# A change to a kernel

A Trainium2 kernel in raw Bass. Each change is traced through the code before it is run; then its result is given, and at the end why.

## The inputs

From the reference program:

~~~python
D_MODEL = 2048
BATCH = 1
SEQ = 128
DEPTH = 1
DEC_BATCH = 1
DEC_SEQ = 256
PAST_LEN = 128
GRID_W = 64
MIX_W = D_MODEL
ML_HEADS = 4
ML_W = MIX_W // 2
ML_DH = ML_W // ML_HEADS
SSM_W = MIX_W - ML_W
SSM_P = 64
SSM_HEADS = SSM_W // SSM_P
SSM_N = 128
SSM_G = 2
SSM_R = SSM_HEADS // SSM_G
CONV_K = 5
CONV_CH = SSM_W + 2 * SSM_G * SSM_N
D_FF = 256 * ((8 * D_MODEL // 3 + 255) // 256)
CHUNK = 128
N_MOD = 9
EPS = 1e-6
COL_SIZES = (ML_W, ML_W, ML_W, ML_W, 2 * ML_HEADS, 2 * ML_HEADS, SSM_W, CONV_CH, 2 * SSM_HEADS)
COL_SPLITS = tuple(sum(COL_SIZES[:i + 1]) for i in range(len(COL_SIZES) - 1))
IN_W = sum(COL_SIZES)
kernel_name = "hybrid_mlstm_ssd_diffusion_step"
_drawn_inputs = setup_inputs
def setup_inputs(seed: int = 0) -> dict:
    key = jax.random.key(seed)
    ks = jax.random.split(key, 26)
    nrm = lambda k, shape, s: jax.random.normal(k, shape, jnp.float32) * s
    dt0 = jnp.exp(jax.random.uniform(ks[13], (DEPTH, 2, SSM_HEADS), jnp.float32, np.log(1e-3), np.log(1e-1)))
    gate_bias = nrm(ks[12], (DEPTH, 2, 2, ML_HEADS), 0.1)
    gate_bias = gate_bias.at[:, 1].add(jnp.linspace(3.0, 6.0, ML_HEADS, dtype=jnp.float32))
    return {
        'x_prompt': nrm(ks[0], (BATCH, SEQ, D_MODEL), 1.0),
        'x_sample': nrm(ks[1], (DEC_BATCH, DEC_SEQ, D_MODEL), 1.0),
        'state_mlstm_C': nrm(ks[2], (DEC_BATCH, DEPTH, 2, ML_HEADS, ML_DH, ML_DH), 0.5),
        'state_mlstm_n': nrm(ks[3], (DEC_BATCH, DEPTH, 2, ML_HEADS, ML_DH), 0.5),
        'state_mlstm_m': nrm(ks[4], (DEC_BATCH, DEPTH, 2, ML_HEADS), 1.0),
        'state_ssm': nrm(ks[5], (DEC_BATCH, DEPTH, 2, SSM_HEADS, SSM_P, SSM_N), 0.5),
        'c': nrm(ks[6], (DEC_BATCH, D_MODEL), 1.0),
        'c_ctx': nrm(ks[7], (D_MODEL,), 1.0),
        'w_ada': nrm(ks[8], (DEPTH, D_MODEL, N_MOD * D_MODEL), D_MODEL ** -0.5),
        'b_ada': nrm(ks[9], (DEPTH, N_MOD * D_MODEL), 0.02),
        'norm_g': 1.0 + nrm(ks[10], (DEPTH, 6, D_MODEL), 0.05),
        'w_in': nrm(ks[11], (DEPTH, D_MODEL, IN_W), D_MODEL ** -0.5),
        'gate_bias': gate_bias,
        'dt_bias': dt0 + jnp.log(-jnp.expm1(-dt0)),
        'a_log': jnp.log(jax.random.uniform(ks[14], (DEPTH, 2, SSM_HEADS), jnp.float32, 1.0, 16.0)),
        'd_skip': 1.0 + nrm(ks[15], (DEPTH, SSM_HEADS), 0.1),
        'conv_w': nrm(ks[16], (DEPTH, CONV_K, CONV_CH), CONV_K ** -0.5),
        'conv_b': nrm(ks[17], (DEPTH, CONV_CH), 0.02),
        'ml_norm_g': 1.0 + nrm(ks[18], (DEPTH, ML_W), 0.05),
        'ssm_norm_g': 1.0 + nrm(ks[19], (DEPTH, SSM_W), 0.05),
        'w_out': nrm(ks[20], (DEPTH, MIX_W, D_MODEL), MIX_W ** -0.5),
        'ffn_w_gate': nrm(ks[21], (DEPTH, 2, D_MODEL, D_FF), D_MODEL ** -0.5),
        'ffn_w_up': nrm(ks[22], (DEPTH, 2, D_MODEL, D_FF), D_MODEL ** -0.5),
        'ffn_w_down': nrm(ks[23], (DEPTH, 2, D_FF, D_MODEL), D_FF ** -0.5),
    }
def setup_inputs(seed=0):
    import zlib
    import numpy as np
    out = dict(_drawn_inputs(seed))
    spreads = {}
    factors = {}
    for name, (base, spread) in spreads.items():
        noise = np.random.default_rng([zlib.crc32(name.encode()), seed]).standard_normal(out[name].shape)
        drawn = base * np.exp(spread * noise) if base else spread * noise
        out[name] = __import__('jax').numpy.asarray(drawn.astype(out[name].dtype))
    for name, factor in factors.items():
        out[name] = (out[name] * factor).astype(out[name].dtype)
    return out
~~~

## The kernel

This version passes the check below. Parts that the changes do not touch are left out, as marked.

~~~python
from contextlib import ExitStack
import concourse.bass as bass
from concourse import mybir
ALU = mybir.AluOpType
ACT = mybir.ActivationFunctionType
F32 = mybir.dt.float32
F32R = mybir.dt.float32r
P = 128
D = 2048
KT = D // P
TOK_P, TOK_S = 128, 256
TOK = TOK_P + TOK_S
NCH = TOK // P
GROUPS = ((0, TOK_P), (TOK_P, TOK))
D_FF = 256 * ((8 * D // 3 + 255) // 256)
# ... lines 16 to 34 left out
XBC_T = (SSM_W + 2 * SSM_G * SSM_N) // P
PK, PC = 4, 256
PW = PK * PC
NR, NS, AHEAD = 8, 4, 3
U = KT // PK
FFN_IT = D_FF // 512
# ... lines 41 to 49 stand in the diff
UNIT_MIX = UNIT_LOOP + 4 * (FFN_IT - 1)
UNIT_LATE = UNIT_MIX + ADA_PASS + ADA_MIX
# ... lines 52 to 58 stand in the diff
    main, ada = list(main), list(ada)
    assert body.count("m") == len(main) and body.count("a") == len(ada)
    return [(ada if kind == "a" else main).pop(0) for kind in body]
def ada_units(n, strips=None):
    return [("a" if strips is None or k < strips else "b", k, q) for k in range(n) for q in range(U)]
def ffn_pieces(n, part):
    if part == "tail":
        return [("d", 0, q) for q in range(DOWN)]
    main = [(kind, s, q) for kind, s in (("g", 0), ("d", 0), ("u", 0), ("g", 1), ("u", 1)) for q in range(DOWN if kind == "d" else U)]
    if part == "first":
        main = [(kind, 0, q) for q in range(0 if n else U - 1, U) for kind in "gu"] + main[-2 * U if n else -U - 1:]
    if n == 0:
        return spread(main, ada_units(ADA_LEAD, 0) if part == "first" else ada_units(4, 0), LEAD_BODY if part == "first" else LOOP_BODY)
    return spread(main, ada_units(2, 0), EARLY_BODY) if part == "early" else main
def sum_events(n, part):
    events, done = {}, 0
    if n == 0 and part == "loop":
# ... lines 76 to 83 stand in the diff
    return {m: events[m] for m in events if m < done}
WIDE = [(0, 4, 0), (4, 4, 8), (8, 2, 4), (10, 2, 12), (12, 2, 6), (14, 2, 14)]
# ... lines 86 to 93 stand in the diff
    START_ORDER += [("a", v, q)] + [piece for at_, piece in zip(MAIN_EXEC, GROUP_PIECES) if at_ == n]
START_AT = {piece: p for p, piece in enumerate(START_PIECES)}
N_START = len(GROUP_PIECES)
MIX_ADA = [("a", ADA_PASS + k, q) for k in range(ADA_MIX) for q in range(U)]
GATE_PIECES = spread([("x", n, q) for q in range(U) for n in (-1, 0)] + [("x", n, q) for n in range(1, XBC_T // 2) for q in range(U)], MIX_ADA, U * "m" + ADA_MIX * U * "am" + (XBC_T // 2 - ADA_MIX) * U * "m")
PASS_PIECES = [("a", 0, q) for q in range(4 * ADA_PASS)]
GATE_ORDER = PASS_PIECES + GATE_PIECES
GATE_PIECES = GATE_PIECES[:AHEAD] + PASS_PIECES + GATE_PIECES[AHEAD:]
MIX_UNITS = [("z", t, range(U)) for t in range(4)] + [("o", t, range(U)) for t in range(4)]
MIX_UNITS += [(col, h, range(U)) for h in range(HEADS) for col in "qkv"]
# ... lines 104 to 108 left out
SLOTS = [(kind, t, q, u, q == parts[0], q == parts[-1]) for u, (kind, t, parts) in enumerate(MIX_UNITS) for q in parts]
# ... lines 110 to 113 left out
SLOT_PIECES = [slot[:3] for slot in SLOTS]
_PHASES = [[k for k, _, _ in part] for part in (
    START_PIECES, ffn_pieces(0, "first"), (FFN_IT - 1) * ffn_pieces(0, "loop"), ffn_pieces(0, "tail"), GATE_PIECES, SLOT_PIECES,
    ffn_pieces(1, "first"), 4 * ffn_pieces(1, "early"), (FFN_IT - 5) * ffn_pieces(1, "loop"), ffn_pieces(1, "tail"))]
FFN1, LOOP1, TAIL1, P_GATES, P_MIX, FFN2, EARLY2, LOOP2, TAIL2, TOTAL = [
    sum(len(x) for x in _PHASES[:n + 1]) for n in range(len(_PHASES))]
P_PART = [{"first": FFN1, "loop": LOOP1}, {"first": FFN2, "early": EARLY2, "loop": LOOP2}]
GATE_STEPS = [(P_GATES + j, *piece) for j, piece in enumerate(GATE_PIECES)]
KINDS = [k for part in _PHASES for k in part]
MAIN = [p for p, k in enumerate(KINDS) if k not in "ab"]
M_OF = {p: m for m, p in enumerate(MAIN)}
# ... lines 125 to 132 left out
for n, piece in enumerate(START_ORDER):
    N_PE[START_AT[piece]] = n + 1
for n, piece in enumerate(GATE_ORDER):
    N_PE[P_GATES + GATE_PIECES.index(piece)] = N_PE[P_GATES - 1] + n + 1
N_B = counts(lambda p: KINDS[p] == "b")
N_LO = counts(lambda p: p in M_OF)
ROW_ML = (0, 64)
# ... lines 140 to 151 stand in the diff
ROOT_TILE = 10
XBC_ORDER = (4, 5, 0, 1, 2, 3)
UNIT_B, UNIT_C = 0, 1
TOK_UNITS = (0, 2, 3, 4, 5)
GATE_AT = {3: 0, 5: 1, 9: 2, 12: 3, 17: 4}
SSM_STEPS = [(g, c, d, n) for g in range(SSM_G) for n, (c, d) in enumerate(STEPS)]
PAIRS = ((0, 1), (2, 3), (5, 4))
def mix_tasks():
# ... lines 160 to 163 left out
    put(2, "cols")
# ... lines 165 to 171 left out
    for n, (g, c, d, step) in enumerate(SSM_STEPS):
# ... lines 173 to 228 left out
def at(const, i, per):
    return const if i is None else i * per + const
# ... lines 231 to 243 left out
def hybrid_step(nc, A):
    with ExitStack() as ctx:
# ... lines 246 to 250 left out
        xn_hi = sb("xn_hi", [P, KT, TOK], F32R)
        xn_lo = sb("xn_lo", [P, KT, TOK], F32R)
# ... lines 253 to 255 left out
        hid_hi = sb("hid_hi", [P, 4, TOK], F32R)
        hid_lo = sb("hid_lo", [P, 4, TOK], F32R)
# ... lines 258 to 280 left out
        PS = ctx.enter_context(nc.psum_tensor("banks", [P, 8, 512], F32))
        psum = [PS[:, b, :] for b in range(8)]
# ... lines 283 to 313 left out
        cols = am(15.125, 4 * NCH * P).rearrange("p (q c r) -> p q c r", q=4, c=NCH)
# ... lines 315 to 357 left out
        w_hi_ready, w_lo_ready, pe_piece = sem("w_hi_ready"), sem("w_lo_ready"), sem("pe_piece")
# ... lines 359 to 368 left out
        silu_ready, hid_ready = sem("silu_ready"), sem("hid_ready")
        hid_hi_ready, hid_lo_ready = sem("hid_hi_ready"), sem("hid_lo_ready")
# ... lines 371 to 393 left out
        def wait_lo(eng, p, i=None, per=0):
            eng.wait_ge(w_lo_ready, of_piece(N_LO, p, i, per))
        def wait_pe(eng, p, i=None, per=0):
            eng.wait_ge(pe_piece, of_piece(N_PE, p, i, per))
        def wait_raw(eng, p, i=None, per=0):
            eng.wait_ge(raw_loaded[p % NR], at(16 * (p // NR + 1), i, 16 * per // NR))
        def slot(p):
            return M_OF[p] % NS
# ... lines 402 to 404 left out
        def by_tile(w):
# ... lines 406 to 411 left out
        w_down = [by_tile(A["ffn_w_down"][0, n]) for n in range(2)]
# ... lines 413 to 427 left out
        def wait_lo_tiles(eng, stage, tiles):
            eng.wait_ge(xn_lo_even, KT // 2 * stage + (tiles + 1) // 2)
            if tiles > 1:
                eng.wait_ge(xn_lo_odd, KT // 2 * stage + tiles // 2)
        def ssm_before(n):
            return (sum(1 for x in SSM_STEPS[:n] if x[1]), sum(1 for x in SSM_STEPS[:n] if x[3] < N_STATE))
        def step_of(n, part, i):
            pieces = ffn_pieces(n, part)
            return 0 if i is None else len(pieces), [(P_PART[n][part] + j, *piece) for j, piece in enumerate(pieces)]
        def tail_of(n):
            return (TAIL1, TAIL2)[n]
        def ada_unit(n, part, k):
            return {"first": ADA_FIRST, "loop": UNIT_LOOP, "early": UNIT_LATE}[part] + k
        def summed(unit):
            return UNIT_SUMS <= unit < UNIT_MIX or unit >= UNIT_LATE
        def sums_before(unit):
            return unit - UNIT_SUMS - (ADA_PASS + ADA_MIX if unit >= UNIT_LATE else 0)
# ... lines 445 to 447 left out
        def gate_bank(n, part, s):
            return 4 if n == 0 and part == "first" and s else 0
        ADA_SEQ = [v for v, _, _ in WIDE] + [UNIT_MIX] + [UNIT_MIX + ADA_PASS + k for k in range(ADA_MIX)]
        def ada_bank(unit):
            return psum[6 + ADA_SEQ.index(unit) % 2]
# ... lines 453 to 459 stand in the diff
        def token_bank(cc, c):
            return (5, 0, 1)[c] if cc % 2 else 2 + c
        OUT_BLOCKS = [(c, cc) for c in range(NCH) for cc in range(4)]
        OUT_BANKS = (7, 6, 4, 3, 2)
        def unit_end(u):
            return P_MIX + max(j for j, slot in enumerate(SLOTS) if slot[3] == u)
        def unit_banks(u):
            return 0 if u % 2 else 2
        def wait_evicted(eng, u):
# ... lines 469 to 477 left out
            else:
                eng.wait_ge(y_done, Y2_BASE + 2 * OUT_DONE.index(t) + 2)
        FRESH_FIRST = [P_GATES, FFN2]
        assert all(p in M_OF for p in FRESH_FIRST)
        with nc.Block() as block:
            @block.sync
            def _(sp):
                def load(p, src, i=None, per=0, tiles=PK):
                    old = p - NR
                    if old >= 0 and KINDS[old] == "a":
                        wait_pe(sp, old, i, per)
                    elif old >= 0 and KINDS[old] == "b":
                        sp.wait_ge(ada_mac, of_piece(N_B, old, i, per, OPS_PIECE))
                    elif old >= 0:
                        wait_lo(sp, old, i, per)
                    dst = w_raw[:, p % NR, :].rearrange("p (k n) -> p k n", k=tiles)
                    sp.dma_start(dst, src).then_inc(raw_loaded[p % NR], 16)
                def block_of(w, c0, q):
                    return w[:, PK * q:PK * q + PK, bass.ds(c0, PC)]
                def load_rows(p, unit, q, h):
                    n = PK // h
                    load(p, w_ada[:, n * q:n * q + n, PC * unit:PC * (unit + h)], tiles=n)
                def load_wide(p, j, k0, i=None, per=0):
                    src = w_down[1][:, bass.ds(k0 + 2 * (j % 2), 2), 512 * (j // 2):512 * (j // 2) + 512]
                    load(p, src, i, per, 2)
                def ffn_step(n, part, it0, i):
                    per, pieces = step_of(n, part, i)
                    f0 = 0 if i is None else i * 512 + 512 * it0
                    u0 = ada_unit(n, part, 0) if i is None else i * ADA_STEPS[part] + ada_unit(n, part, 0)
                    for p, kind, s, q in pieces:
                        if kind in "ab":
                            src = block_of(w_ada, (u0 + s) * PC, q)
                        elif kind == "d" and n:
                            load_wide(p, q, i * PK + PK * (it0 - 1), i, per)
                            continue
                        elif kind == "d":
                            src = w_down[n][:, bass.ds(i * PK + PK * (it0 - 1), PK), PC * q:PC * q + PC]
                        else:
                            src = block_of(w_gate[n] if kind == "g" else w_up[n], f0 + PC * s, q)
                        load(p, src, i, per)
                def ffn(n):
                    for part, it0, times in FFN_PARTS[n]:
                        if times == 1:
                            ffn_step(n, part, it0, None)
# ... lines 522 to 532 stand in the diff
                        sp.dma_start(x_tok[:, 1:3, :], A["x_sample"][0].rearrange("(c p) n -> p c n", p=P)).then_inc(x_loaded, 16)
                    if kind == "a":
                        load_rows(p, WIDE_OF[v][1], q, WIDE_OF[v][0])
                    else:
                        load(p, block_of(w_gate[0] if kind == "g" else w_up[0], PC * v, q))
                ffn(0)
                sp.wait_ge(gw_ready, 1)
                for p, kind, n, q in GATE_STEPS:
                    if kind == "a":
                        load_rows(p, UNIT_MIX + n, q, ada_wide(UNIT_MIX + n))
                    elif n < 0:
                        load(p, gw_pad[:, PK * q:PK * q + PK, :])
                    else:
                        load(p, block_of(w_in, COL_XBC + PC * XBC_ORDER[n], q))
                column = {"z": COL_Z, "o": COL_O, "q": COL_Q, "k": COL_K, "v": COL_V}
                for j, (kind, t, q, u, first, last) in enumerate(SLOTS):
                    load(P_MIX + j, block_of(w_in, column[kind] + PC * t, q) if kind in column else block_of(w_out, PC * t, q))
# ... lines 550 to 554 left out
                for n, (c, cc) in enumerate(OUT_BLOCKS):
# ... lines 556 to 562 left out
            @block.tensor
            def _(pe):
                def product(out, w, off, hi, lo, start, stop):
                    wh = w_hi[:, w, off:off + P]
                    pe.matmul(out, wh, hi, start=start, stop=False)
                    pe.matmul(out, wh, lo, start=False, stop=False)
# ... lines 569 to 580 stand in the diff
                    n = PK // h
                    wait_raw(pe, p)
                    if q == 0:
                        if unit in (WIDE[0][0], WIDE[1][0]):
                            pe.wait_ge(ada_clear, 1)
                        else:
                            pe.wait_ge(ada_done, ada_free(unit))
                    for s in range(PK):
                        last = pe.matmul(ada_bank(unit)[32 * s:32 * s + 2, 0:PC], cT[:, n * q + s // h, :],
                                         w_raw[:, p % NR, s * PC:s * PC + PC], start=(q == 0), stop=(q == KT // n - 1))
                    last.then_inc(pe_piece, 1)
                def ada_sum_rows(unit, i=None, each=0):
                    if unit == UNIT_LATE:
                        pe.wait_ge(ada_clear, 2)
                    pe.wait_ge(ada_mac, at(OPS_UNIT * (sums_before(unit) + 1), i, OPS_UNIT * each))
                    pe.wait_ge(ada_done, at(unit, i, each))
# ... lines 597 to 601 left out
                def ada_columns(unit, i=None, each=0):
                    h = ada_wide(unit)
                    pe.wait_ge(ada_row_ready, at(unit + h, i, each))
                    if summed(unit):
                        pe.matmul(psum[7][:, PC:PC + 4], ada_row[:, 0:P], idn[:, 0:P:32], start=True, stop=True).then_inc(ada_cols, 1)
                        return
                    for f in range(2):
                        last = pe.matmul(ada_bank(unit)[:, PC + 2 * h * f:PC + 2 * h * f + 2 * h], ada_row[:, P * f:P * f + P], SEL[h],
                                         start=True, stop=True)
                    last.then_inc(ada_cols, h)
# ... lines 612 to 614 left out
                def square_sum(name, k):
                    base, count = SQ[name]
                    pe.wait_ge(sq_ready, base + k + 1)
                    if k == 0 and base:
                        pe.wait_ge(std_ready, SQ_ORDER.index(name))
                    pe.matmul(sum_bank(name)[:, 0:TOK], ones[:, :], sq[:, (base + k) % 2, :], start=(k == 0),
                              stop=(k == KT - 1)).then_inc(ss_mm, 1)
                def added_sum(name):
# ... lines 623 to 625 left out
                    if base:
                        pe.wait_ge(std_ready, SQ_ORDER.index(name))
# ... lines 628 to 642 left out
                for n, (v, q) in enumerate(ADA_PIECES):
                    ada_piece(START_AT["a", v, q], q, v)
                    if pending is not None:
                        ada_columns(pending)
# ... lines 647 to 649 left out
                    if n == U - 1:
# ... lines 651 to 653 left out
                    if n == len(ADA_PIECES) - 1:
                        ada_columns(pending)
                    for at_, (kind, s, part) in zip(MAIN_EXEC, GROUP_PIECES):
                        if at_ == n:
                            pe.wait_ge(xT_ready, KT)
                            pe.wait_ge(x_rows, 1)
                            unit_piece(START_AT[kind, s, part], part, 4 * s if kind == "g" else 2, fresh=0)
# ... lines 661 to 670 left out
                    if t == ROOT_TILE:
                        pe.wait_ge(x_diag, 1)
                        pe.matmul(ROOT_BANK[:, 0:TOK], ones[:, :], x_dia[:, :, :].rearrange("p c t -> p (c t)"), start=True, stop=True).then_inc(x_spread, 1)
                def ffn(n):
                    tiles_before = KT * (FFN_IT * n) + (KT if n else 0)
# ... lines 676 to 683 stand in the diff
                            pe.wait_ge(y_done, at(Y3_BASE + Y3_STEP * it + NCH * (cc - 1), i, Y3_STEP))
                        for c in range(NCH):
                            out = psum[token_bank(cc, c)][:, :]
                            for k in range(2):
                                kk = 2 * half + k
                                hi, lo = hid_hi[:, kk, P * c:P * c + P], hid_lo[:, kk, P * c:P * c + P]
                                wh, wl = w_hi[:, slot(p), 512 * k:512 * k + 512], w_lo[:, slot(p), 512 * k:512 * k + 512]
                                pe.matmul(out, hi, wh, start=(kk == 0), stop=False)
                                pe.matmul(out, lo, wh, start=False, stop=False)
                                last = pe.matmul(out, hi, wl, start=False, stop=(kk == PK - 1))
                        last.then_inc(pe_piece, 1)
                    def down_piece(p, j, it, i=None, part=None):
                        if n:
                            wide_piece(p, j, it, i, part)
                            return
                        wait_lo(pe, p, i, 0 if i is None else len(ffn_pieces(n, part)))
                        if j == 0:
                            pe.wait_ge(hid_lo_ready, at(4 * (FFN_IT * n + it + 1), i, 4))
                        if j >= 2:
                            pe.wait_ge(y_done, at(tiles_before + KT * it + 2 * j - 2, i, KT))
                        for f in range(2):
                            bank = (4 if j % 2 else 2) + f
                            for k in range(PK):
# ... lines 707 to 712 stand in the diff
                        events, done = sum_events(n, part), 0
                        for p, kind, s, q in pieces:
                            if kind == "b":
                                continue
                            read = 4 * (FFN_IT * n + it0) + 2 * s
                            if kind == "g" and q == 0 and read:
                                pe.wait_ge(silu_ready, at(read, i, 4))
                            if kind == "u" and q == 0 and (s or first) and read:
                                pe.wait_ge(hid_ready, at(read, i, 4))
                            if n and q == 0 and not first and (kind, s) in (("u", 0), ("g", 1)):
                                pe.wait_ge(y_done, at(Y3_BASE + Y3_STEP * (it0 - 1) + (Y3_STEP if s else 3 * NCH), i, Y3_STEP))
                            elif kind == "u" and q == 0 and not first and n == 0:
                                pe.wait_ge(y_done, at(tiles_before + KT * (it0 - 1) + (KT if s else KT - 2), i, KT))
                            if kind == "d":
                                down_piece(p, q, it0 - 1, i, part)
                            else:
                                fresh = (2 if n else 0) if first and (kind, s) == ("g", 0) else None
                                unit_piece(p, q, gate_bank(n, part, s) if kind == "g" else 2, i, per, fresh)
                            for what, b in events.get(done, ()):
                                (ada_sum_rows if what == "sums" else ada_columns)(ada_unit(n, part, b), i, ADA_STEPS[part])
                            done += 1
                    for part, it0, times in FFN_PARTS[n]:
                        if times == 1:
                            step(part, it0, None)
# ... lines 737 to 746 stand in the diff
                    for p, kind, n, q in GATE_STEPS:
                        if kind == "a" and n == 0 and q0 <= q < q1:
                            ada_piece(p, q, UNIT_MIX)
                ffn(0)
                pass_pieces(0, NR)
                for k in range(KT):
                    square_sum("x1", k)
                pass_pieces(NR, 4 * ADA_PASS)
                stay_awake(WAKE_PASS)
                def conv_transposes(n):
                    for f in range(2):
                        m = 2 * TOK_UNITS.index(n) + f
# ... lines 759 to 766 left out
                for p, kind, n, q in GATE_STEPS:
                    if kind == "a":
                        if n == 0:
                            continue
                        if n == ADA_PASS and q == 0:
                            ada_columns(UNIT_MIX)
                        ada_piece(p, q, UNIT_MIX + n)
                        if q == U - 1:
                            pending = UNIT_MIX + n
# ... lines 776 to 780 left out
                    unit_piece(p, q, 0 if n % 2 else 2, fresh=1 if n < 0 else None)
                    if pending is not None:
                        ada_columns(pending)
                        pending = None
                    if q == U - 1 and n - 1 in TOK_UNITS:
                        conv_transposes(n - 1)
                def mix_piece(j):
                    kind, t, q, u, first, last = SLOTS[j]
# ... lines 789 to 794 left out
                    if kind in "AFB":
                        pe.wait_ge(mix_lo, 4 * OUT_PARTS.index(q) + 4)
# ... lines 797 to 800 left out
                    ins.then_inc(pe_piece, 1)
# ... lines 802 to 820 left out
                def state(d):
                    pe.wait_ge(sr_loaded, 32)
                    pe.wait_ge(dec_ready, 1)
                    for half in range(2):
                        if d:
                            pe.wait_ge(st_ready, half + 1)
# ... lines 827 to 975 left out
                for n, (c, cc) in enumerate(OUT_BLOCKS):
                    if n >= len(OUT_BANKS):
                        pe.wait_ge(out_ready, n - len(OUT_BANKS) + 1)
                    elif OUT_BANKS[n] < 6:
                        pe.wait_ge(y_done, Y3_BASE + Y3_STEP * FFN_IT - NCH)
# ... lines 981 to 985 left out
            def _(act):
                def split(p, i=None, per=0):
                    first, p = p, ahead(p)
                    if p is not None and first not in FRESH_FIRST:
                        make_hi(p, i, per)
                def make_hi(p, i=None, per=0):
                    wait_raw(act, p, i, per)
                    if M_OF[p] >= NS:
                        wait_pe(act, MAIN[M_OF[p] - NS], i, per)
                    act.activation(w_hi[:, slot(p), :], w_raw[:, p % NR, :], ACT.Copy).then_inc(w_hi_ready, 1)
# ... lines 996 to 1003 left out
                def hi_of(stage, tiles=range(KT)):
                    for k in tiles:
                        act.wait_ge(xt_done, KT * stage + k + 1)
                        for grp, (t0, t1) in enumerate(GROUPS):
                            last = act.activation(xn_hi[:, k, t0:t1] if k % 2 else xt[:, k % 4, t0:t1], xt[:, k % 4, t0:t1], ACT.Identity,
                                                  bias=modT[:, 3 * stage * KT + k, grp:grp + 1])
                        if k % 2 == 0:
                            last.then_inc(hn_ready, 1)
                            act.wait_ge(hn_ready, KT // 2 * stage + k // 2 + 1)
                            last = act.activation(xn_hi[:, k, :], xt[:, k % 4, :], ACT.Copy)
                        last.then_inc(xn_hi_ready, 1)
                def ffn(n):
                    def posts(part, it, s, kind, p_end, i, per):
                        for f in range(2):
                            m = 4 * (FFN_IT * n + it) + 2 * s + f
                            if kind == "g":
                                if f == 0:
                                    wait_pe(act, p_end, i, per)
                                if m >= 2:
                                    act.wait_ge(hid_ready, at(m - 1, i, 4))
                                act.activation(sg[:, f, :], psum[gate_bank(n, part, s) + f][:, 0:TOK], ACT.Silu).then_inc(silu_ready, 1)
                            else:
                                act.wait_ge(hid_ready, at(m + 1, i, 4))
                                act.activation(hid_hi[:, 2 * s + f, :], hidf[:, f, :], ACT.Copy).then_inc(hid_hi_ready, 1)
                    def step(part, it0, i):
                        per, pieces = step_of(n, part, i)
                        for p, kind, s, q in pieces:
                            early = part == "first" and n == 0 and s == 0
                            if kind not in "ab" and not early:
                                split(p, i, per)
# ... lines 1034 to 1040 stand in the diff
                            step(part, it0, None)
                        else:
                            with act.Fori(0, times) as i:
                                step(part, it0, i)
                        if part == "early":
                            act.wait_ge(g_ready, 1)
                            for g in range(2):
                                act.dma_start(g_wait[g].rearrange("(k p) -> p k", p=P), coefG[:, :, g], allow_slow_non_contiguous=True).then_inc(g_stored, 16)
                    name, added = "y1", KT * (FFN_IT - 1)
# ... lines 1050 to 1052 left out
                    for j in range(DOWN):
                        split(tail_of(n) + j)
# ... lines 1055 to 1061 left out
                for n, src in enumerate((A["c_ctx"], A["c"][0])):
                    act.dma_start(vec_rows[KT * n:KT * n + KT, 4, :], src.rearrange("(k p) -> k p", p=P)).then_inc(cond_loaded, 16)
                for n, (rows, block_, src) in enumerate((
# ... lines 1065 to 1124 left out
                for p, kind, n, q in GATE_STEPS:
# ... lines 1126 to 1128 left out
                    if n >= 0 and q == U - 1:
                        for f in range(2):
# ... lines 1131 to 1133 left out
                            else:
                                dst = cvs[:, f, :]
                                if n > 2:
                                    act.wait_ge(conv_tr, 2 * TOK_UNITS.index(n) + f - 1)
# ... lines 1138 to 1199 left out
                def carried_numerators(h, pair):
                    if pair:
                        act.wait_ge(m_int, 2 * h + pair)
                        act.wait_ge(m_h, 3 * h + pair)
                        for s, n in enumerate(PAIRS[pair]):
                            c, d = STEPS[n]
                            row = ROW_ML[d] + h
                            act.activation(ti[:, s, :], psum[6 + s][:, 0:VW], ACT.Copy, scale=cols[:, C_E, c, row:row + 1]).then_inc(m_ti, 1)
# ... lines 1208 to 1226 left out
                def mix_high(part):
# ... lines 1228 to 1234 left out
                    for k in range(4 * part, 4 * part + 4):
                        act.activation(xn_hi[:, k, :], mix_tile(k), ACT.Copy).then_inc(mix_hi, 1)
# ... lines 1237 to 1296 left out
            def _(dve):
# ... lines 1298 to 1314 left out
                def inverse_root(name):
                    dve.wait_ge(std_ready, SQ_ORDER.index(name) + 1)
# ... lines 1317 to 1366 left out
                def ada_rows_out(p, unit):
                    wait_pe(dve, p)
                    if unit:
                        dve.wait_ge(ada_cols, unit)
                    dve.tensor_copy(ada_row[:, :], ada_bank(unit)[:, 0:PC]).then_inc(ada_row_ready, ada_wide(unit))
                def ada_mac_piece(p, q, i, per):
# ... lines 1373 to 1375 left out
                    for k in range(PK):
                        for g in range(2):
                            o = 2 * k + g
                            before = of_piece(N_B, p, None, per, OPS_PIECE) - OPS_PIECE + o - 1
                            if before > 0:
                                dve.wait_ge(ada_mac, of_piece(N_B, p, i, per, OPS_PIECE) - OPS_PIECE + o - 1 if i is not None else before)
# ... lines 1382 to 1389 left out
                def ada_sums_out(unit, i=None, each=0):
                    dve.wait_ge(ada_summed, at(sums_before(unit) + 1, i, each))
                    dve.tensor_copy(ada_row[:, 0:P], psum[7][:, 0:P]).then_inc(ada_row_ready, 1)
                def ada_store(unit, i=None, each=0, t0=None):
                    h = ada_wide(unit)
                    dve.wait_ge(ada_cols, at(unit + h, i, each))
# ... lines 1396 to 1426 left out
                def ffn(n):
                    tiles_before = KT * (FFN_IT * n) + (KT if n else 0)
                    def add_wide(p, j, it, i=None, per=0):
# ... lines 1430 to 1433 left out
                        for c in range(NCH):
                            if it or i is not None:
                                dve.wait_ge(y_done, at(Y3_BASE + Y3_STEP * (it - 1) + NCH * cc + c + 1, i, Y3_STEP))
                            tile = y_tok[:, c, 512 * cc:512 * cc + 512]
                            dve.tensor_tensor(tile, tile, psum[token_bank(cc, c)][:, :], ALU.add).then_inc(y_done, 1)
                    def add_down(p, j, it, i=None, per=0):
                        if n:
                            add_wide(p, j, it, i, per)
                            return
                        wait_pe(dve, p, i, per)
                        for f in range(2):
                            t = 2 * j + f
                            if it or i is not None:
                                before = tiles_before + KT * it + t + 1 - KT
                                if before > 0:
                                    dve.wait_ge(y_done, at(before, i, KT))
                            dve.tensor_tensor(y[:, t, :], y[:, t, :], psum[(4 if j % 2 else 2) + f][:, 0:TOK], ALU.add).then_inc(y_done, 1)
                    def hidden(p_end, it, s, i, per):
                        wait_pe(dve, p_end, i, per)
                        for f in range(2):
                            m = 4 * (FFN_IT * n + it) + 2 * s + f
                            dve.wait_ge(silu_ready, at(m + 1, i, 4))
                            if m >= 2:
                                dve.wait_ge(hid_lo_ready, at(m - 1, i, 4))
                            dve.tensor_tensor(hidf[:, f, :], sg[:, f, :], psum[2 + f][:, 0:TOK], ALU.mult).then_inc(hid_ready, 1)
                    def step(part, it0, i):
                        per, pieces = step_of(n, part, i)
                        events, done = sum_events(n, part), 0
                        for p, kind, s, q in pieces:
# ... lines 1463 to 1465 left out
                            if kind == "d":
                                add_down(p, q, it0 - 1, i, per)
                            if kind == "u" and q == U - 1:
                                hidden(p, it0, s, i, per)
                            for what, b in events.get(done, ()):
                                (ada_sums_out if what == "sums" else ada_store)(ada_unit(n, part, b), i, ADA_STEPS[part])
                            done += 1
                    for part, it0, times in FFN_PARTS[n]:
                        if times == 1:
                            step(part, it0, None)
                            dve.wait_ge(y_zeroed, n + 1)
                        else:
                            with dve.Fori(0, times) as i:
                                step(part, it0, i)
# ... lines 1480 to 1487 stand in the diff
                            continue
                        if j == 0:
                            ada_store(UNIT_MIX - 1)
                        if j == 0:
                            dve.wait_ge(hid_lo_ready, 4 * FFN_IT * (n + 1))
# ... lines 1493 to 1540 left out
                dve.wait_ge(ada_done, UNIT_MIX)
# ... lines 1542 to 1547 left out
                def gate_part(m):
                    if m == 0:
                        wait_pe(dve, next(p for p, *piece in GATE_STEPS if piece == ["x", -1, U - 1]))
# ... lines 1551 to 1664 left out
                def columns():
                    for kind in range(4):
# ... lines 1667 to 1669 left out
                        dve.tensor_copy(cols[:, kind, :, :], psum[4 + kind][:, 0:TOK].rearrange("p (c r) -> p c r", c=NCH)).then_inc(cols_ready, 1)
                    dve.tensor_copy(dbc[:, :], psum[7][:, TOK:TOK + P]).then_inc(dec_ready, 1)
                def state(d):
                    for half in range(2):
                        dve.wait_ge(st_tr, 2 * d + half + 1)
                        dve.tensor_copy(ST[:, d, GRP_W * half:GRP_W * half + GRP_W], psum[6 + half][:, :]).then_inc(st_ready, 1)
# ... lines 1676 to 1685 left out
                def weights(n):
                    g, c, d, step = SSM_STEPS[n]
                    half = seg[:, n % 2, 0:4, :]
                    dve.wait_ge(cb_ready, 2)
                    dve.wait_ge(ss_exp, n + 1)
                    dve.tensor_tensor(half, half, cb_all[:, NCH * g + c, :].unsqueeze(1).broadcast_to((P, 4, P)), ALU.mult).then_inc(ss_wd, 1)
# ... lines 1692 to 1778 left out
                def numerators(h, pair):
                    first, second = [P * c + ROW_ML[d] + h for c, d in (STEPS[n] for n in PAIRS[pair])]
# ... lines 1781 to 1806 left out
                def state_update(h, n):
                    c, d = STEPS[n]
                    row = ROW_ML[d] + h
                    b0 = 6 if n in (1, 2) else 4
                    dve.wait_ge(m_upd, N_STATE * h + n + 1)
                    if c:
                        dve.wait_ge(c_loaded[h % 2], 64 * (h // 2 + 1))
                        dve.scalar_tensor_tensor(out=cst[h % 2][:, d, :, :], in0=cst[h % 2][:, d, :, :], scalar=dbc[:, row:row + 1],
                                                 in1=PS[:, b0:b0 + 2, 0:VW], op0=ALU.mult, op1=ALU.add).then_inc(m_c, 1)
                    else:
                        if h:
                            dve.wait_ge(m_cstored, 64 * h)
                        dve.tensor_copy(c_out[n][:, :, :], PS[:, b0:b0 + 2, 0:VW]).then_inc(m_c, 1)
# ... lines 1820 to 1911 left out
                dve.wait_ge(y_done, KT * (FFN_IT + 1))
# ... lines 1913 to 1924 left out
            def _(pool):
                own = Tally(pool, pool_step)
                link = own.link
                def split(p, i=None, per=0):
                    first, p = p, ahead(p)
                    if p is not None and first not in FRESH_FIRST:
                        make_lo(p, i, per)
                def make_lo(p, i=None, per=0):
                    pool.wait_ge(w_hi_ready, of_piece(N_HI, p, i, per))
                    pool.tensor_tensor(w_lo[:, slot(p), :], w_raw[:, p % NR, :], w_hi[:, slot(p), :].bitcast(F32),
                                       ALU.subtract).then_inc(w_lo_ready, 1)
                def even_low(stage, tiles=range(0, KT, 2)):
                    for k in tiles:
                        pool.wait_ge(xn_hi_ready, KT * stage + k + 1)
                        pool.tensor_tensor(xn_lo[:, k, :], xt[:, k % 4, :], xn_hi[:, k, :].bitcast(F32), ALU.subtract).then_inc(xn_lo_even, 1)
# ... lines 1940 to 1943 left out
                def ffn(n):
                    def hid_lo_part(it, s, i):
                        for f in range(2):
                            m = 4 * (FFN_IT * n + it) + 2 * s + f
                            pool.wait_ge(hid_hi_ready, at(m + 1, i, 4))
                            pool.tensor_tensor(hid_lo[:, 2 * s + f, :], hidf[:, f, :], hid_hi[:, 2 * s + f, :].bitcast(F32),
                                               ALU.subtract).then_inc(hid_lo_ready, 1)
                    def step(part, it0, i):
                        per, pieces = step_of(n, part, i)
                        for p, kind, s, q in pieces:
                            early = part == "first" and n == 0 and s == 0
                            if kind not in "ab" and not early:
                                split(p, i, per)
                            if n and part == "first" and (kind, s) == ("g", 1):
                                last = pool.memset(y[:, 4 * q:4 * q + 4, :], 0.0)
                                if q == U - 1:
                                    last.then_inc(y_zeroed, 1)
# ... lines 1961 to 1967 stand in the diff
                            step(part, it0, None)
                        else:
                            with pool.Fori(0, times) as i:
                                step(part, it0, i)
                    for j in range(DOWN):
                        split(tail_of(n) + j)
# ... lines 1974 to 2001 left out
                for kind, k in PREPARE:
                    if kind == "t":
                        even_low(0, (2 * k,))
                    else:
                        make_lo(MAIN[k])
# ... lines 2007 to 2043 left out
                def weights(n):
                    g, c, d, step = SSM_STEPS[n]
                    half = seg[:, n % 2, 4:8, :]
                    pool.wait_ge(cb_ready, 2)
                    pool.wait_ge(ss_exp, n + 1)
                    pool.tensor_tensor(half, half, cb_all[:, NCH * g + c, :].unsqueeze(1).broadcast_to((P, 4, P)), ALU.mult).then_inc(ss_wp, 1)
# ... lines 2050 to 2112 left out
~~~

## The check

Each version is built for the chip and then run in the instruction-level simulator with its race detector on. The run must end, and the outputs must be finite and agree with the reference within bounds. A version can fail by a data race, a semaphore race, a deadlock, NaN or inf, wrong values, a read of memory that it has not written, or a refusal by the build. The simulator fills memory that was never written with NaN and refuses most reads of bytes that still belong to an earlier tile. The race detector takes semaphore waits and drains, with what follows from them, as order. Queue order serves between TensorE's matmuls and transposes, except in the row-tile case below; on another engine it does not order a compute instruction's write after an earlier compute instruction's read, whatever the distance. It also counts as data races, when nothing orders them, two engines on one PSUM bank and 32-partition quadrant, reads included; two matmuls from different row tiles of one tiling mode into one bank and quadrant; and two Pool instructions in which different Q7 cores both read or both write the same 16 partitions, the cores being counted from each operand's start partition. A wait on an engine's compute instruction covers its earlier compute instructions. Most reads of SBUF or PSUM bytes last written under another tensor's name are refused, padding included.

## Change 1, to the kernel above

~~~diff
--- before.py
+++ after.py
@@ -41,9 +41,9 @@
 DOWN = D // PC
 ADA_T = N_MOD * KT
 ADA_FIRST = KT
-ADA_LEAD = 2
+ADA_LEAD = 1
 ADA_STEPS = {"first": 0, "loop": 4, "early": 2}
-ADA_PASS, ADA_MIX = 4, 2
+ADA_PASS, ADA_MIX = 4, 3
 FFN_PARTS = [[("first", 0, 1), ("loop", 1, FFN_IT - 1)], [("first", 0, 1), ("early", 1, 4), ("loop", 5, FFN_IT - 5)]]
 UNIT_LOOP = ADA_FIRST + ADA_LEAD
 UNIT_SUMS = ADA_FIRST
@@ -52,7 +52,7 @@
 OPS_PIECE = 2 * PK
 OPS_UNIT = OPS_PIECE * U
 SPREAD_END = "amamamm"
-LEAD_BODY = "mmaaaaam" + SPREAD_END
+LEAD_BODY = "mmam" + SPREAD_END
 LOOP_BODY = "mmmam" + 5 * SPREAD_END
 EARLY_BODY = "mmm" + 4 * "ammam" + 9 * "m"
 def spread(main, ada, body):
@@ -76,8 +76,7 @@
         events[0] = [("cols", -1)]
     for kind, s, q in ffn_pieces(n, part):
         if kind == "b" and q == U - 1:
-            lag = 2 if part == "first" and s == 0 else 1
-            for m, what in ((done + lag, "sums"), (done + lag + 1, "cols")):
+            for m, what in ((done + 1, "sums"), (done + 2, "cols")):
                 events.setdefault(m, []).append((what, s))
         done += kind not in "ab"
     assert all(what == "cols" and m == done for m in events if m >= done for what, _ in events[m])
@@ -86,8 +85,8 @@
 WIDE_OF = {v: (h, c) for v, h, c in WIDE}
 ADA_PIECES = [(v, q) for v, h, _ in WIDE for q in range(4 * h)]
 GROUP_PIECES = [(kind, s, q) for q in range(U - 1) for kind, s in (("g", 0), ("u", 0), ("g", 1))]
-MAIN_LOAD = (32, 36, 40, 44, 48, 52, 55, 57, 59)
-MAIN_EXEC = (37, 41, 45, 49, 53, 57, 60, 63, 63)
+MAIN_LOAD = (28, 33, 37, 42, 46, 50, 54, 57, 59)
+MAIN_EXEC = (36, 39, 43, 47, 51, 55, 59, 63, 63)
 START_PIECES, START_ORDER = [], []
 for n, (v, q) in enumerate(ADA_PIECES):
     START_PIECES += [("a", v, q)] + [piece for at_, piece in zip(MAIN_LOAD, GROUP_PIECES) if at_ == n]
@@ -140,12 +139,13 @@
 ROW_SS = (32, 96)
 SCAN = ((0, 64), (64, 128))
 MASKED = -1e30
-WAKE_Y, WAKE_X, WAKE_PASS = 20, 34, 8
+WAKE_Y, WAKE_X, WAKE_PASS = 20, 34, 24
 STEPS = ((0, 0), (0, 1), (1, 0), (2, 1), (2, 0), (1, 1))
 N_STATE = 4
 FIRST_VISIT = (0, 2, 3)
-PREPARE = [("t", 0), ("w", 0), ("t", 1), ("w", 1), ("t", 2), ("t", 3), ("w", 2), ("w", 3), ("w", 4), ("t", 4), ("t", 5), ("w", 5), ("w", 6), ("w", 7), ("w", 8),
-           ("t", 6), ("w", 9), ("t", 7), ("w", 10)]
+TAIL_ORDER = ((0, 1, 2, 3, 4, 5, 6, 7), (0, 2, 1, 3, 4, 5, 6, 7))
+PREPARE = [("w", 0), ("t", 0), ("t", 1), ("w", 1), ("t", 2), ("t", 3), ("w", 2), ("w", 3), ("w", 4), ("t", 4), ("t", 5), ("w", 5), ("w", 6), ("w", 7), ("w", 8),
+           ("w", 9), ("w", 10), ("t", 6), ("t", 7), ("w", 11), ("w", 12)]
 CLEAR_AT = (2, 3, 6, 7)
 FIRST_TILE = 2
 X_LOAD = 0
@@ -453,7 +453,7 @@
         def ada_wide(unit):
             return ADA_PASS if unit == UNIT_MIX else WIDE_OF[unit][0] if unit in WIDE_OF else 1
         def ada_free(unit):
-            return unit if unit >= UNIT_MIX else ADA_SEQ[ADA_SEQ.index(unit) - 1]
+            return unit if unit == UNIT_MIX else ADA_SEQ[ADA_SEQ.index(unit) - 1]
         Y2_BASE = KT * FFN_IT
         Y3_BASE = KT * (FFN_IT + 1)
         Y3_STEP = 4 * NCH
@@ -522,11 +522,11 @@
                         else:
                             with sp.Fori(0, times) as i:
                                 ffn_step(n, part, it0, i)
-                    for j in range(DOWN):
+                    for m, j in enumerate(TAIL_ORDER[n]):
                         if n:
-                            load_wide(tail_of(n) + j, j, D_FF // P - PK)
+                            load_wide(tail_of(n) + m, j, D_FF // P - PK)
                         else:
-                            load(tail_of(n) + j, w_down[n][:, D_FF // P - PK:, PC * j:PC * j + PC])
+                            load(tail_of(n) + m, w_down[n][:, D_FF // P - PK:, PC * j:PC * j + PC])
                 for p, (kind, v, q) in enumerate(START_PIECES):
                     if p == X_LOAD:
                         sp.dma_start(x_tok[:, 0, :], A["x_prompt"][0]).then_inc(x_loaded, 16)
@@ -569,12 +569,13 @@
                     return pe.matmul(out, w_lo[:, w, off:off + P], hi, start=False, stop=stop)
                 def unit_piece(p, q, b0, i=None, per=0, fresh=None):
                     wait_lo(pe, p, i, per)
-                    if fresh is not None:
-                        wait_lo_tiles(pe, fresh, PK * (q + 1))
-                    for f in range(2):
-                        for k in range(PK):
-                            last = product(psum[b0 + f][:, 0:TOK], slot(p), k * PC + f * P, xn_hi[:, PK * q + k, :],
-                                           xn_lo[:, PK * q + k, :], q == 0 and k == 0, q == U - 1 and k == PK - 1)
+                    by_column = [(f, k) for f in range(2) for k in range(PK)]
+                    by_tile = [(f, k) for k in range(PK) for f in range(2)]
+                    for f, k in by_column if fresh is None else by_tile:
+                        if fresh is not None and f == 0:
+                            wait_lo_tiles(pe, fresh, PK * q + k + 1)
+                        last = product(psum[b0 + f][:, 0:TOK], slot(p), k * PC + f * P, xn_hi[:, PK * q + k, :],
+                                       xn_lo[:, PK * q + k, :], q == 0 and k == 0, q == U - 1 and k == PK - 1)
                     last.then_inc(pe_piece, 1)
                 def ada_piece(p, q, unit):
                     h = ada_wide(unit)
@@ -676,8 +677,8 @@
                     def wide_piece(p, j, it, i=None, part=None):
                         cc, half = divmod(j, 2)
                         wait_lo(pe, p, i, 0 if i is None else len(ffn_pieces(n, part)))
-                        if j == 0:
-                            pe.wait_ge(hid_lo_ready, at(4 * (FFN_IT * n + it + 1), i, 4))
+                        if j == 0 or part is None:
+                            pe.wait_ge(hid_lo_ready, at(4 * (FFN_IT * n + it + 1) - (0 if half or part is not None else 2), i, 4))
                         if j == 2 and part is not None:
                             pe.wait_ge(silu_ready, at(4 * (FFN_IT * n + it + 1) + 2, i, 4))
                         if half == 0 and cc >= 2:
@@ -707,6 +708,22 @@
                                 last = product(psum[bank][:, 0:TOK], slot(p), k * PC + f * P, hid_hi[:, k, :],
                                                hid_lo[:, k, :], k == 0, k == PK - 1)
                         last.then_inc(pe_piece, 1)
+                    def first_two_down(p):
+                        hid_before = 4 * (FFN_IT * n + FFN_IT - 1)
+                        for half in range(2):
+                            for j in range(2):
+                                if half == 0:
+                                    wait_lo(pe, p + j)
+                                if j == 0:
+                                    pe.wait_ge(hid_lo_ready, hid_before + 2 * half + 2)
+                                for f in range(2):
+                                    for k in (2 * half, 2 * half + 1):
+                                        last = product(psum[(4 if j else 2) + f][:, 0:TOK], slot(p + j), k * PC + f * P, hid_hi[:, k, :],
+                                                       hid_lo[:, k, :], k == 0, k == PK - 1)
+                                if half:
+                                    last.then_inc(pe_piece, 1)
+                                elif j == 0:
+                                    ada_columns(UNIT_MIX - 1)
                     def step(part, it0, i):
                         per, pieces = step_of(n, part, i)
                         first = i is None
@@ -737,10 +754,11 @@
                         else:
                             with pe.Fori(0, times) as i:
                                 step(part, it0, i)
-                    for j in range(DOWN):
-                        down_piece(tail_of(n) + j, j, FFN_IT - 1)
-                        if n == 0 and j == 0:
-                            ada_columns(UNIT_MIX - 1)
+                    if n == 0:
+                        first_two_down(tail_of(n))
+                    for m, j in enumerate(TAIL_ORDER[n]):
+                        if n or j >= 2:
+                            down_piece(tail_of(n) + m, j, FFN_IT - 1)
                     if n == 0:
                         added_sum("y1")
                 def pass_pieces(q0, q1):
@@ -1034,7 +1052,7 @@
                             if kind in "gu" and q == U - 1:
                                 posts(part, it0, s, kind, p, i, per)
                             if kind == "u" and early:
-                                for m in MAIN[N_START + 2:N_START + 2 + AHEAD]:
+                                for m in MAIN[N_START + 4:N_START + 2 + AHEAD]:
                                     make_hi(m)
                     for part, it0, times in FFN_PARTS[n]:
                         if times == 1:
@@ -1480,8 +1498,8 @@
                         if part == "early":
                             late_coefs()
                     name = "y1"
-                    for j in range(DOWN):
-                        add_down(tail_of(n) + j, j, FFN_IT - 1)
+                    for m, j in enumerate(TAIL_ORDER[n]):
+                        add_down(tail_of(n) + m, j, FFN_IT - 1)
                         if n:
                             if j % 2:
                                 finished(j // 2)
@@ -1961,7 +1979,7 @@
                             if kind == "u" and q == U - 1:
                                 hid_lo_part(it0, s, i)
                             if kind == "u" and early:
-                                for m in MAIN[N_START + 2:N_START + 2 + AHEAD]:
+                                for m in MAIN[N_START + 4:N_START + 2 + AHEAD]:
                                     make_lo(m)
                     for part, it0, times in FFN_PARTS[n]:
                         if times == 1:
~~~

### Trace

1. Hunks in order.
- Constants: ADA_LEAD 2→1, ADA_MIX 2→3. These move UNIT_LOOP, UNIT_MIX and the ada unit numbers.
- LEAD_BODY becomes `"mmam" + SPREAD_END`.
- sum_events: a lag of 1 everywhere.
- MAIN_LOAD/MAIN_EXEC: w_raw load order and PE order of the nine start pieces.
- WAKE_PASS, TAIL_ORDER (new) and PREPARE, which now covers w0..w12.
- ada_free: the `ada_done` wait for units past UNIT_MIX (banks 6, 7).
- SP tail loads follow TAIL_ORDER.
- unit_piece: tile-major matmul order with finer waits when `fresh` is set.
- wide_piece: a smaller `hid_lo_ready` wait in the tail.
- first_two_down (new): PSUM banks 2..5, hid_hi/hid_lo, `pe_piece`.
- PE tail loop; ACT and Pool early make_hi/make_lo slice; DVE tail loop.

2. Unit arithmetic. D_FF = 256*22 = 5632, so FFN_IT = 11. UNIT_LOOP = 16+1 = 17, UNIT_MIX = 17+40 = 57, UNIT_LATE = 57+4+3 = 64, and 64+8 = 72 units of 256 columns, which is 18432. `sums_before(64)` = 64-16-7 = 41, and the summed units 16..56 number 41. The totals match.

3. Spread strings. "mmamamamamm" holds 7 m and 4 a. The main list is g0q3, u0q3, g1q3 and u1q0..3, which is 7, and `ada_units(1, 0)` gives 4. GATE body: 4 + 12 + 12 = 28 m against 8+20 = 28, and 12 a against 3*4. Both asserts hold.

4. sum_events for "first": the last b comes at done = 5, so sums fall at 6 and cols at 7 = done. The assert permits cols there, and the loop's `("cols", -1)` picks up unit 16. Closed.

5. ada_free: ADA_SEQ ends 57, 61, 62, 63 on banks 6, 7, 6, 7. Unit 61 waits for `ada_done` 57, so every store before unit 57's is done, those through bank 7 included. Unit 62 waits for 61, so unit 57's bank 6 is free; 63 waits for 62, so 61's bank 7 is free. Some other users of banks 6 and 7 stand in left-out lines.

6. Does the new start order deadlock? Load positions of the nine mains are 29, 35, 40, 46, 51, 56, 61, 65, 68. w0 needs position 29, whose load waits for a21. Piece a21 belongs to unit 4 and needs only `ada_clear`, so putting w0 before t0 is fed. w3 (46) waits for a36; w8 (68) waits for a54 and MAIN[4]; w11 (position 76) waits for w8's release and MAIN[7]; w12 (78) waits for a61 and MAIN[8]. MAIN[7] and MAIN[8] run after a63 and need tiles up to 12, hence t0..t5, which precede w5. t6 and t7 are needed first by MAIN[9]. No cycle is found in the printed lines. The DVE order of tiles against rows is left out.

7. The make_hi slice is MAIN[13:14]. PREPARE covers 0..12, and `split` at MAIN[11] continues at 14. None is skipped or doubled.

8. unit_piece: the wait before tile k asks for PK*q+k+1 tiles, and both f banks use that tile after it. `start` and `stop` still fall on k = 0 of q = 0 and on the last k, per bank. Sound.

9. first_two_down, n = 0. hid_before = 4*10 = 40. For half 0, j = 0 the PE waits are `wait_lo(pe, p + j)` and `hid_lo_ready` ≥ 42. Those cover hid tiles 0 and 1 (s = 0 of iteration 10), which are the operands for k = 0, 1. Operands are satisfied.

10. What stands in the output banks? The j = 0 product goes to `psum[(4 if j else 2) + f]`, banks 2 and 3, with `start = (k == 0)`. The strip before it on PE is u1, also in banks 2 and 3 (`gate_bank(...) if kind == "g" else 2`). Its result is read by DVE: `hidden` does `wait_pe(dve, p_end...)` for u1 q3, then `tensor_tensor(hidf, sg, psum[2 + f]...)` for m = 42 and 43. Does anything hold PE until those two reads are over?

11. Candidate orders. `hid_lo_ready` ≥ 42 counts m = 0..41, so it covers the DVE reads of m = 40 and 41 only; 43 and 44 would be the counts for m = 42 and 43. The removed path waited `4 * (FFN_IT * n + it + 1)` = 44 at j = 0, which did cover them.

12. wait_lo for the first tail piece: ahead is three mains, so ACT and Pool make it while handling u1 q1. Its slot wait is PE's u1 q0, four mains back. Both come before u1 q3 ends, which `hidden` waits for, so this orders nothing after `hidden`.

13. The last loop iteration ends with `ada_sum_rows(56)` after u1 q3. It waits for `ada_mac` of unit 56, whose last b piece precedes the last two mains, and for `ada_done` 56, whose store comes at main 19. Both DVE events precede `hidden` of s = 1. `ada_columns(UNIT_MIX - 1)` does wait for a DVE row copied after `hidden`, but it is issued after the half-0 matmuls of j = 0. No line closes the question.

14. So PE's start matmul into bank 2 follows u1 q3 directly while DVE is only released by u1 q3. The Trainium skill's PSUM page states that a TensorE write against a VectorE read in one bank and quadrant is a collision and that nothing arbitrates. The first tail matmul would also overwrite the up product before it is multiplied.

15. wide_piece in the n = 1 tail: j = 0 waits 4*(11+10+1)-2 = 86 and writes `token_bank(0, c)` = 2, 3, 4, while `hidden` for m = 86 and 87 still reads banks 2 and 3. The same hole occurs later. j = 2 writes 5, 0, 1: banks 0 and 1 are read by the silu of g1, but the make_hi of tail piece 1 is later on ACT, so `wait_lo` covers that read.

16. TAIL_ORDER elsewhere: SP, PE and DVE all use position m for the piece and j for the column. DVE adds cc = 0 at j = 1 and then cc = 1 at j = 3, so `y_done` keeps its order.

17. Weighing: build counts and start order close where printed. The unordered write of banks 2 and 3 against the DVE read in the n = 0 tail exists on every schedule and is met first; wrong values would only follow from it. The forecast is a data race on a PSUM bank.

Verdict before the run: it fails with a data race (chance of passing: 4 in 100).

### Result

The version failed with a data race.

~~~text
PsumBankConflict: PSUM bank conflict (core 0): DVE READ(banks) and the earlier PE WRITE(banks) both use PSUM bank 2, partitions 0-31, and nothing orders them: the earlier instruction is PE instruction #6671 and engine DVE is only synchronized with PE instructions through #6666.
Prior Instruction I-3058 :  PE Matmult wait:S[hid_lo_ready]>=42 out=[dt.float32@banks_set+1024:[[4096, 128], [1, 384]]] in=[dt.float32r@hid_hi_set:[[1536, 128], [1, 384]], dt.float32r@w_hi_set:[[4096, 128], [1, 128]]] start_tensor_calc=True stop_tensor_calc=False tile_size=(128, 128) tile_position=(0, 0) 
Current Instruction I-12580 : DVE TensorTensor wait:S[hid_lo_ready]>=R[DVE_tmp_12339] out=[dt.float32@AM_set+7680:[[11008, 128], [1, 384]]] in=[dt.float32@AM_set+6912:[[11008, 128], [1, 384]], dt.float32@banks_set+1024:[[4096, 128], [1, 384]]] op=AluOpType.mult  update:S[hid_ready]++1
~~~

## Trying a fix

Steps 10 to 14 found it: PE #6671, waiting for `hid_lo_ready` ≥ 42, starts bank 2 while DVE, ordered only through PE #6666, still reads it. A repair must wait for `hid_ready` 44 before that write, and 88 in step 15's n = 1 tail, keeping the halves split.

~~~diff
--- before.py
+++ after.py
@@ -678,4 +678,6 @@
                         cc, half = divmod(j, 2)
                         wait_lo(pe, p, i, 0 if i is None else len(ffn_pieces(n, part)))
+                        if j == 0 and part is None:
+                            pe.wait_ge(hid_ready, 4 * (FFN_IT * n + it + 1))
                         if j == 0 or part is None:
                             pe.wait_ge(hid_lo_ready, at(4 * (FFN_IT * n + it + 1) - (0 if half or part is not None else 2), i, 4))
@@ -711,4 +713,5 @@
                     def first_two_down(p):
                         hid_before = 4 * (FFN_IT * n + FFN_IT - 1)
+                        pe.wait_ge(hid_ready, hid_before + 4)
                         for half in range(2):
                             for j in range(2):
~~~

`hid_ready` 44 and 88 count the DVE reads of banks 2 and 3 for the last two hidden tiles, and those reads need only pieces already issued, so no cycle arises. DVE waited for silu first, which also frees banks 0 and 1. Banks 4 and 5 were freed by the last strip's `y_done` wait. The main risk is a second fault in left-out lines around the third mix unit or the preparation order. Chance of passing: 82 in 100.

The patched version passed the check.

The pass confirms that the patched order satisfies the check; the patched version was not run on a chip. It cures the fault, because `hid_ready` 44 follows both DVE reads. The try's "must wait for `hid_ready` 44 before that write" is stricter than the rule: the first write of bank 2 needs only 43, the count of the read of m = 42, and 44 is what bank 3 needs; the same holds for 87 and 88 in the n = 1 tail. It gives up an overlap: the wait stands before every matmul of `first_two_down`, though the j = 1 products go to banks 4 and 5, which could be filled first. No run tested the 88 wait for n = 1 alone.

## Why change 1 failed

The deciding rule is the check's: two engines on one PSUM bank and quadrant need an order. Before the change, the count of 44 at j = 0 supplied it, because the low parts of m = 42 and 43 follow both DVE reads. The Trainium skill's PSUM page says that the hardware does not arbitrate a TensorE write against a VectorE read, so a chip would be harmed where the two overlap, and also where the write lands before the read, since the up product is then lost (not run).

The trace in hindsight. The forecast before the run was right. Steps 11 and 14 decided it; step 11 holds, and so does the conclusion of step 14. Its word "directly" is loose: `ada_sum_rows(56)` stands on PE between u1 q3 and the first tail matmul, as step 13 says, and its printed waits are for DVE events that come before `hidden`, so it does not order PE after the reads.

Step 12 overstates with "Both come before u1 q3 ends": PE's u1 q0 does, but nothing printed orders making the first tail piece against the end of u1 q3. Its conclusion, that `wait_lo` does not order PE after `hidden`, stands; `ahead` itself is left out. Step 6's "needs only `ada_clear`" is too strong: `ada_piece` also waits for its raw piece, and the printed PE loop runs `ada_columns(pending)`, which waits for a DVE row, between the ada pieces.

Step 15's hole in the n = 1 tail is real by the code and was not reported by the failing run. The patched version closes it with `hid_ready` ≥ 88 at j = 0. Step 16 rests partly on left-out lines of `add_wide`. That the failing run got this far settles the builder asserts of steps 3 and 4.

To carry over. When a wait is lowered to the count that the operands need, check what else the old count covered, above all another engine's last read of the PSUM bank that the instruction now starts to write.
